# A change to a kernel

A Trainium2 kernel in raw Bass. Each change is traced through the code before it is run; then its result is given, and at the end why.

## The inputs

From the reference program:

~~~python
D_MODEL = 1024
BATCH = 1
SEQ = 512
DEPTH = 1
DEC_BATCH = 8
DEC_SEQ = 16
PAST_LEN = 512
CHUNK = 64
N_MEM = 256
EPS = 1e-6
GDN_HEADS = 4
GDN_DK = 128
GDN_DV = 128
GDN_CONV = 4
GDN_QK = GDN_HEADS * GDN_DK
GDN_V = GDN_HEADS * GDN_DV
GDN_CONV_DIM = 2 * GDN_QK + GDN_V
SC_DIM = 256
SC_GROUPS = 4
SC_CONV = 3
SB_HEADS = 4
SB_DH = 64
SB_W = SB_HEADS * SB_DH
SB_BLOCK = 128
D_MIX = GDN_V + SC_DIM + SB_W
IN_SIZES = (GDN_QK, GDN_QK, GDN_V, GDN_V, GDN_HEADS, GDN_HEADS,
            SC_DIM, SC_DIM, SC_DIM, SB_W, SB_W, SB_W)
D_IN = 2 * GDN_QK + 2 * GDN_V + 2 * GDN_HEADS + 3 * SC_DIM + 3 * SB_W
MEM_HEADS = 4
MEM_DH = 128
MEM_W = MEM_HEADS * MEM_DH
D_FF = 2816
FFN_CONV = 3
kernel_name = "hybrid_streaming_encoder_step"
F32 = jnp.float32
~~~

The reference program's inputs, by name, type and shape:

~~~text
x_prompt: float32 [1, 512, 1024]
x_sample: float32 [8, 16, 1024]
mem_prompt: float32 [1, 256, 1024]
state_gdn: float32 [1, 8, 4, 128, 128]
cache_gdn_conv: float32 [1, 8, 3, 1536]
cache_sc_conv: float32 [1, 8, 2, 256]
cache_sb_k: float32 [1, 8, 512, 4, 64]
cache_sb_v: float32 [1, 8, 512, 4, 64]
cache_mem_k: float32 [1, 8, 256, 4, 128]
cache_mem_v: float32 [1, 8, 256, 4, 128]
cache_ffn_conv: float32 [1, 8, 2, 2816]
norm_mix_g: float32 [1, 1024]
w_in: float32 [1, 1024, 3592]
gdn_conv_w: float32 [1, 4, 1536]
gdn_A_log: float32 [1, 4]
gdn_dt_bias: float32 [1, 4]
gdn_norm_g: float32 [1, 128]
sc_conv_w: float32 [1, 3, 256]
sc_norm_g: float32 [1, 256]
sb_norm_g: float32 [1, 256]
w_mix_out: float32 [1, 1024, 1024]
norm_mem_g: float32 [1, 1024]
mem_in_norm_g: float32 [1, 1024]
w_mq: float32 [1, 1024, 512]
w_mk: float32 [1, 1024, 512]
w_mv: float32 [1, 1024, 512]
mq_norm_g: float32 [1, 128]
mk_norm_g: float32 [1, 128]
w_mo: float32 [1, 512, 1024]
norm_ffn_g: float32 [1, 1024]
w_gate: float32 [1, 1024, 2816]
w_up: float32 [1, 1024, 2816]
ffn_conv_w: float32 [1, 3, 2816]
w_down: float32 [1, 2816, 1024]
~~~

## The kernel

This version passes the check below. Parts that the changes do not touch are left out, as marked.

~~~python
import concourse.bass as bass
from concourse import mybir
from contextlib import ExitStack
import math
F32 = mybir.dt.float32
F32R = mybir.dt.float32r
ALU = mybir.AluOpType
ACT = mybir.ActivationFunctionType
AX = mybir.AxisListType
P = 128
D_MODEL, SEQ, DEC_BATCH, DEC_SEQ, PAST_LEN = 1024, 512, 8, 16, 512
KD = D_MODEL // P
TOK = SEQ + DEC_BATCH * DEC_SEQ
PT = SEQ // P
NT = TOK // P
# ... lines 16 to 22 left out
FT = D_FF // P
# ... lines 24 to 26 left out
PAD = 3
RMAX = 14.0
RING = 6
BLK = 2048
# ... lines 31 to 33 left out
X_PARTS = 4
# ... lines 35 to 58 left out
SEVEN = {"gate": range(2, 11), "up": range(1, 11)}
R5 = R3 + FT * TOK * 4
MEMV = R5 + NT * 2048 + 2 * TOK * 4 + HEADS * N_MEM * 4
def hybrid_step(nc, A, O):
    ctx = ExitStack()
    with ctx:
# ... lines 65 to 121 left out
        wraw = [at(f"wraw{n}", [P, BLK], R2 + BLK * 4 * n) for n in range(3)]
        wlo = [at(f"wlo{n}", [P, BLK], R2 + BLK * 4 * n, F32R) for n in range(3)]
        whi_gate = at("whi_gate", [P, BLK], EARLY + 4096, F32R)
        whi = [at(f"whi{n}", [P, BLK], R2 + BLK * 4 * (3 + n), F32R) for n in range(2)]
# ... lines 126 to 142 left out
        xn2 = [at(f"xn2{n}", [P, D_MODEL], R3 + 34816 + 4096 * n) for n in range(2)]
# ... lines 144 to 158 left out
        lead_hi, lead_lo = [at(f"lead_{n}", [P, LEAD, TOK], R0 + LEAD * TOK * 4 * i, F32R) for i, n in enumerate(("hi", "lo"))]
        first_hi, first_lo = [at(f"first_{n}", [P, FIRST, TOK], EARLY + FIRST * TOK * 4 * i, F32R) for i, n in enumerate(("hi", "lo"))]
# ... lines 161 to 182 left out
        T_AT = {"gate": (R0, R0 + 6144), "up": (RF, at_ones)}
# ... lines 184 to 224 left out
        scst = keep("scst", [P, 2, 18])
        flanes = at("flanes", [P, FT * 19], R5)
        fcw = flanes[:, 0:FT * 3].rearrange("p (a b) -> p a b", b=3)
        cacheF = flanes[:, FT * 3:FT * 19].rearrange("p (a b) -> p a b", b=16)
        fcst = at("fcst", [P, FT, 18], R5 + 1696)
        assert at_r5[0] <= 229344, at_r5[0]
        bank = [ctx.enter_context(nc.psum_tensor(f"bank{b}", [P, 512], F32)) for b in range(8)]
        bank_full = [sem(f"bank_full{b}") for b in range(8)]
        bank_free = [sem(f"bank_free{b}") for b in range(8)]
        w_loaded = [sem(f"w_loaded{n}") for n in range(3)]
        s = {n: sem(n) for n in (
            "eps_ready", "ident_ready", "consts", "small_loaded", "gains_loaded", "w_first", "w_first_lo", *[f"x_loaded{n}" for n in range(X_PARTS)], "ones_ready", "xhi_ready", "xlo_ready", "sqx_ready", "sqs_ready", "rx_ready",
            "hf_ready", "hhi_ready", "hlo_ready", "mrow_loaded", "memT_loaded", "mem_hi", "mem_lo", "mk_rstd", "pz_ready", "rstd_ready", "xn_ready", "h_hi_ready",
            "w_hi_ready", "w_lo_ready", "w_lo_dve", "w8_ready", "add4_ready", "kstep", "conv_done", "cq_zeros", "sig_ready", "silu_done", "sq_ready",
            "l2_ready", "ratio_act", "ratio_ready", "decay_row", "decay_src", "beta_src", "gates", "gates_act", "dif_ready", "dt_ready", "dtu_ready", "small_exp",
            "lt_ready", "xt0_ready", "xb_ready", "xt_zero", "lb_ready", "lm_ready", "kd_ready", *[f"v_cache_loaded{n}" for n in range(DEC_BATCH)],
            *[f"k_cache_loaded{n}" for n in range(DEC_BATCH)], "yb_ready", "apart_zero", "apart_ready", "A_ready", "q_blocks", "past_ready", "st_loaded", "vm_ready", "sqf_ready", "rf_ready", "y_ready",
            "yhi_ready", "ylo_ready", "xres_loaded", "gm_loaded", "f_loaded", "qroot_ready", "qscale_ready",
            "max_ready", "prob_ready", "om_hi", "qz_ready", "ffn_conv", "ffn_silu", "ahi_ready",
            "alo_ready", "out_sb", "out_mk", "out_mv", "out_rows", "out_frows", "out_pstate", "out_sstate",
            "quarters", "s_raw", "s_hi", "s_lo", *[f"t{n}_{k}" for n in ("raw", "hi", "lo") for k in ("gate", "up")],
            "rows_kept", "rows_back", "tap_ready", "out_y", "dve_chain", "act_chain", "pool_chain")}
        def flat(t):
# ... lines 248 to 287 left out
        def on_dve(i):
            return i not in B_OUT[0]
# ... lines 290 to 308 left out
        def seventh(kind, j):
            return j - SEVEN[kind][0] + 1
# ... lines 311 to 314 left out
        def rows(w, k0, nk, c0):
            blocks.append((w[k0 * P:(k0 + nk) * P, c0:c0 + 512].rearrange("(k p) c -> p k c", p=P), nk, 512))
# ... lines 317 to 323 left out
        B_OUT = [[rows(A["w_mix_out"], k, 4, 512 * h) for k in (4, 0)] for h in range(2)]
        B_MK = [rows(A["w_mk"], k, 4, 0) for k in (0, 4)]
        B_MQ = [cols(A["w_mq"], 256 * n) for n in range(2)]
        B_MV = [rows(A["w_mv"], k, 4, 0) for k in (0, 4)]
        B_MO = [[rows(A["w_mo"], 0, 4, 512 * h)] for h in range(2)]
# ... lines 329 to 333 left out
        def wv(t, i):
            _, nk, n = blocks[i]
            if t is whi and i == B_GU[0][0]:
                return whi_gate[:, :].rearrange("p (k c) -> p k c", k=nk)
            return t[i % len(t)][:, 0:nk * n].rearrange("p (k c) -> p k c", k=nk)
# ... lines 339 to 342 left out
        GN = (4, 5, 6, 7, 0, 1, 2, 3)
# ... lines 344 to 359 left out
        def _(pe):
# ... lines 361 to 372 left out
            def step(ins, key):
                ins.then_inc(s["kstep"], 1)
                ksteps[0] += 1
                ends[key] = ("k", ksteps[0])
            def across(name, i, hi, lo, cs=(0, 1), ready=lambda c, k: None):
                lo_cut(pe, i)
                wh, wl = wv(whi, i), wv(wlo, i)
                for c in cs:
                    keys = [(name, c, h) for h in range(2)]
                    bs = [take(k) for k in keys]
                    for k in range(KD):
                        ready(c, k)
                        for w, parts in ((wh, (hi, lo)), (wl, (hi,))):
                            for h in range(2):
                                for a in parts:
                                    ins = T.matmul(bank[bs[h]][:, 0:HALF], w[:, k, c * P:(c + 1) * P],
                                                   a[:, k, h * HALF:(h + 1) * HALF],
                                                   start=(k == 0 and w is wh and a is hi),
                                                   stop=(k == KD - 1 and w is wl))
                                if k == KD - 1 and w is wl:
                                    done(ins, keys[h])
                ends[i] = ("bank", keys[1])
            def across_half(name, i, h):
                lo_cut(pe, i)
                wh, wl = wv(whi, i), wv(wlo, i)
                hs = slice(h * HALF, (h + 1) * HALF)
                for c in range(2):
                    b = take((name, c, h))
                    for k in range(KD):
                        cs = slice(c * P, (c + 1) * P)
                        o = bank[b][:, 0:HALF]
                        T.matmul(o, wh[:, k, cs], hhi[:, k, hs], start=(k == 0), stop=False)
                        T.matmul(o, wh[:, k, cs], hlo[:, k, hs], start=False, stop=False)
                        ins = T.matmul(o, wl[:, k, cs], hhi[:, k, hs], start=False, stop=(k == KD - 1))
# ... lines 407 to 409 left out
            def unit(name, i, c, h, at="bulk", ks=range(KD)):
                if c == 0 and h == 0 and ks[0] == 0:
                    lo_cut(pe, i)
                wh, wl = wv(whi, i), wv(wlo, i)
                hs, cs = slice(h * HALF, (h + 1) * HALF), slice(c * P, (c + 1) * P)
                o = bank[take((name, c, h), at=at) if ks[0] == 0 else use[name, c, h][0]][:, 0:HALF]
                for k in ks:
                    T.matmul(o, wh[:, k, cs], hhi[:, k, hs], start=(k == 0), stop=False)
                    T.matmul(o, wh[:, k, cs], hlo[:, k, hs], start=False, stop=False)
                    ins = T.matmul(o, wl[:, k, cs], hhi[:, k, hs], start=False, stop=(k == KD - 1))
# ... lines 420 to 434 left out
            def down(name, half, blks, left, tiles, ready=None, behind=lambda i: None, cut=lo_cut):
                keys = [(name, half, t) for t in range(tiles)]
                bs = [take(k) for k in keys]
                nk = sum(blocks[i][1] for i in blks)
                k = 0
                for i in blks:
                    cut(pe, i)
                    wh, wl = wv(whi, i), wv(wlo, i)
                    for kk in range(blocks[i][1]):
# ... lines 444 to 449 stand in the diff
                            T.matmul(o, hi[:, t * P:(t + 1) * P], wl[:, kk, :], start=False, stop=False)
                            ins = T.matmul(o, lo[:, t * P:(t + 1) * P], wh[:, kk, :], start=False, stop=(k == nk - 1))
                            if k == nk - 1:
                                done(ins, keys[t])
                        if k < nk - 1:
                            step(ins, (name, half, k))
                        else:
                            ends[(name, half, k)] = ("bank", keys[-1])
# ... lines 458 to 464 stand in the diff
                for i in blks:
                    if ts[0] == 0:
                        lo_cut(pe, i)
                    wh, wl = wv(whi, i), wv(wlo, i)
                    for b, t in zip(bs, ts):
                        tt = slice(t * P, (t + 1) * P)
                        for kk in range(blocks[i][1]):
                            hi, lo = left(half, k + kk)
                            T.matmul(bank[b][:, :], hi[:, tt], wh[:, kk, :], start=(k + kk == 0), stop=False)
                            T.matmul(bank[b][:, :], hi[:, tt], wl[:, kk, :], start=False, stop=False)
                            ins = T.matmul(bank[b][:, :], lo[:, tt], wh[:, kk, :], start=False, stop=(k + kk == nk - 1))
                        if i == blks[-1]:
                            done(ins, (name, half, t))
                    k += blocks[i][1]
                    if ts[-1] == NT - 1:
                        if k < nk:
# ... lines 481 to 486 stand in the diff
                    for g in range(2):
                        last.append(T.transpose(bank[use[outs[g]][0]][:, BLOCK * j:BLOCK * j + BLOCK],
                                                src[half64(g), :], ident[half64(g), half64(g)]))
                for ins, key in zip(last, outs):
                    done(ins, key)
            def turn_rows(kind, n, src, ready):
                pe.wait_ge(s["xn_ready"], ready)
                outs = [(kind, n, g) for g in range(2)]
                for key in outs:
                    take(key)
                turn_halves(outs, [src[:, k * P:(k + 1) * P] for k in range(KD)])
# ... lines 498 to 521 left out
            def turn_probs(n):
# ... lines 523 to 525 left out
                lo = 640 - nb * P
                for g in range((nb + 3) // 4):
                    b = take(("AT", n, g))
                    for j in range(4 * g, min(nb, 4 * g + 4)):
                        ins = T.transpose(bank[b][:, (j % 4) * P:(j % 4 + 1) * P],
                                          att_a[n % DEEP][:, lo + j * P:lo + (j + 1) * P], ident[:, :])
                    done(ins, ("AT", n, g))
            oc = {}
            def values_of_pair(n0, n1, hp, i):
# ... lines 535 to 547 left out
                else:
                    step(ins, ("av", n1))
# ... lines 550 to 570 left out
            def turn_values(n):
# ... lines 572 to 574 left out
                evacuated(pe, ("ov", n))
                ins = T.transpose(bank[oc[2]][:, x * P:(x + 1) * P], ovs[x % 2][:, :], ident[:, :])
                if x == 3:
                    done(ins, ("oc", 2))
                    ends[("av", n)] = ("bank", ("oc", 2))
                else:
                    step(ins, ("av", n))
            pe.wait_ge(s["ones_ready"], 1)
            for n in range(WARM):
# ... lines 584 to 590 stand in the diff
                    lo_cut(pe, B_CK[1])
                if k == 5:
                    pe.wait_ge(s["sqs_ready"], X_PARTS)
                    for g in range(2):
                        b = take(("rx", g), long=True)
                        done(T.matmul(bank[b][:, 0:HALF], ones[:, :], sqx[0][:, 0, g * HALF:(g + 1) * HALF],
                                      start=True, stop=True), ("rx", g))
                if k == 7:
                    pe.wait_ge(s["ident_ready"], 1)
                    pe.wait_ge(s["rx_ready"], 1)
# ... lines 601 to 604 left out
                pe.wait_ge(s["xlo_ready"], k + 1)
            down("ck", 0, B_CK, lambda h, k: (xhi[:, k, :], xlo[:, k, :]), NT, ready_x, cut=lambda eng, i: None)
# ... lines 607 to 627 left out
            def turn_keys():
                for t in range(NT):
                    evacuated(pe, ("ck", 0, t))
                for hp in range(2):
                    for g, ts in enumerate(((0, 1, 2, 3), (4,))):
                        b = take(("kT", hp, g))
                        for j, t in enumerate(ts):
                            ins = T.transpose(bank[b][:, j * P:(j + 1) * P], ckv[:, t, hp * P:(hp + 1) * P], ident[:, :])
                        done(ins, ("kT", hp, g))
            def square_sums():
                pe.wait_ge(s["consts"], 1)
                bs = [take(("l2", h)) for h in range(2)]
                for part in range(2):
                    pe.wait_ge(s["sq_ready"], 4 * part + 4)
                    for h in range(2):
                        for g in range(HEADS):
                            ins = T.matmul(bank[bs[h]][32 * g:32 * g + 32, 0:HALF], pick[:, 32 - part:64 - part],
# ... lines 645 to 656 left out
            for u, (name, i, c, h) in enumerate(UNITS):
# ... lines 658 to 665 left out
                if u not in EVENT_AT:
                    continue
# ... lines 668 to 691 left out
            def key_products(i):
                tt = slice(i * P, (i + 1) * P)
                for name, f0 in (("kk", 4), ("qk", 0)):
# ... lines 695 to 775 left out
            def w_part(i):
                evacuated(pe, ("dX", (LEVELS if i < PT else SAMPLE_LEVELS) - 1, i))
                pe.wait_ge(s["kd_ready"], 1 if i == PT else i + 2)
                b = take(("wT", i))
                kb = smp_kb if i == PT else scr[2 + i % 2]
                for h in range(HEADS):
                    ins = T.matmul(bank[b][:, h * P:(h + 1) * P], kb[:, h, :], XT[i][:, h, :], start=True, stop=True)
                done(ins, ("wT", i))
# ... lines 784 to 789 left out
            def by_sample(b, h, left):
                for b2 in range(2):
                    for p in range(DEC_BATCH // 2):
                        r = slice(32 * p, 32 * p + 32)
                        ins = T.matmul(bank[b][r, h * P:(h + 1) * P], left[:, b2, h, r], stS[:, 2 * p + b2, h, :],
# ... lines 795 to 832 left out
            w_part(PT)
            w_part(0)
            turn_vk(1)
            for i in range(PT):
# ... lines 837 to 848 left out
                if i + 1 < PT:
                    w_part(i + 1)
# ... lines 851 to 878 left out
            def ready_y(h, k):
                if h == 0 and k == 1:
                    sample_states(3)
                if h == 0 and 2 <= k <= 5:
                    group_sum(2 + k)
                pe.wait_ge(s["ylo_ready"], k + 1)
            ring[0] = "out"
            left_y = lambda h, k: (mxhi[:, GN[k], :], mxlo[:, GN[k], :])
# ... lines 887 to 896 stand in the diff
                wh, wl = wv(whi, blks[part]), wv(wlo, blks[part])
                for kk in range(4):
                    k = 4 * part + kk
                    for t in range(2):
                        o, tt = bank[bs[t]][:, :], slice(t * P, (t + 1) * P)
                        T.matmul(o, mhi[:, k, tt], wh[:, kk, :], start=(k == 0), stop=False)
                        T.matmul(o, mhi[:, k, tt], wl[:, kk, :], start=False, stop=False)
                        ins = T.matmul(o, mlo[:, k, tt], wh[:, kk, :], start=False, stop=(k == KD - 1))
                        if k == KD - 1:
                            done(ins, (name, 0, t))
                    if kk < 3:
                        behind(kk)
                if part == 0:
                    step(ins, blks[0])
# ... lines 911 to 917 stand in the diff
            for h in range(2):
                for n, g in turned[NT * h:NT * h + NT]:
                    evacuated(pe, ("norm2", n, g))
                across_half(("mq", 0), B_MQ[0], h)
            across(("mq", 1), B_MQ[1], hhi, hlo, cs=(0,))
            for t in range(2):
                evacuated(pe, ("mk", 0, t))
                b = take(("memkT", t))
# ... lines 926 to 930 left out
            def query_sums(kk):
                if kk == 1:
# ... lines 933 to 949 left out
            memory_rows("mv", B_MV, 0, mv_banks, behind=query_sums)
# ... lines 951 to 1022 left out
            def mem_out(n, *halves):
                evacuated(pe, ("om", n))
                for half in halves or range(2):
                    rows_tiles("mo", half, B_MO[half], lambda h, k: (omhi[:, k, :], omlo[:, k, :]), (n,))
            def turn_norm3(n):
                turn_rows("norm3", n, xn3[n % 2], NT + n + 1)
# ... lines 1029 to 1032 left out
            memory_rows("mv", B_MV, 1, mv_banks)
# ... lines 1034 to 1055 left out
            across_half(("gate", 0), B_GU[0][0], 0)
# ... lines 1057 to 1061 left out
            across_half(("gate", 0), B_GU[0][0], 1)
            across_half(("up", 0), B_GU[0][1], 1)
            def seven(kind, j):
                i, name = gu_block(kind, j), (kind, j)
                lo_cut(pe, i)
                wh, wl = wv(whi, i), wv(wlo, i)
                def product(key, w, a):
                    o = bank[take(key)][:, 0:HALF]
                    for k in range(half_block):
                        T.matmul(o, w[0][:, k, :], a[0][:, k, :], start=(k == 0), stop=False)
                        T.matmul(o, w[0][:, k, :], a[1][:, k, :], start=False, stop=False)
                        ins = T.matmul(o, w[1][:, k, :], a[0][:, k, :], start=False, stop=(k == half_block - 1))
                    done(ins, key)
                def w_part(k, c):
                    return corner(wh, k, c), corner(wl, k, c)
                def t_part(n):
                    return thi[kind][:, n], tlo[kind][:, n]
                def x_part(c, k):
# ... lines 1080 to 1092 stand in the diff
                ends[i] = ("bank", (name, 1, 0))
            for j in range(1, FT // 2):
                for kind in ("gate", "up"):
                    if j in SEVEN[kind]:
                        seven(kind, j)
                    else:
                        across((kind, j), gu_block(kind, j), hhi, hlo)
            def ready_a(h, k):
                pe.wait_ge(s["alo_ready"], FT * h + k + 1)
# ... lines 1102 to 1106 left out
        def _(sp):
            D = sp.dma_start
            def load_w(i):
                if i >= 3:
                    passed(sp, i - 3)
                D(wv(wraw, i), blocks[i][0]).then_inc(w_loaded[i % 3], 16)
            D(gains[:, :, :], A["gains"]).then_inc(s["gains_loaded"], 16)
            D(wv(wraw, 0)[:, 0:2, :], blocks[0][0][:, 0:2, :]).then_inc(s["w_first"], 16)
            for p in range(X_PARTS):
                if p == 1:
                    D(wv(wraw, 0)[:, 2:4, :], blocks[0][0][:, 2:4, :]).then_inc(w_loaded[0], 16)
                D(xT[:, 2 * p:2 * p + 2, :], A["xT"][:, 2 * p:2 * p + 2, :]).then_inc(s[f"x_loaded{p}"], 16)
            load_w(1)
            D(lanes[:, :], A["lanes"]).then_inc(s["small_loaded"], 16)
# ... lines 1121 to 1129 left out
            for i in range(3, B_OUT[0][0]):
# ... lines 1131 to 1151 left out
                if i == B_QKV[1]:
                    for t in range(NT):
                        evacuated(sp, ("ck", 0, t))
# ... lines 1155 to 1161 left out
            for i in B_OUT[0]:
# ... lines 1163 to 1166 left out
            load_w(B_OUT[1][0])
# ... lines 1168 to 1179 left out
            load_w(B_OUT[1][1])
# ... lines 1181 to 1185 left out
            for i in range(B_MK[0], B_MO[0][0] + 1):
                load_w(i)
                if i == B_MQ[1]:
                    D(gffn[:, :], A["norm_ffn_g"].partition_broadcast(P)).then_inc(s["gm_loaded"], 16)
                    for t in range(2):
                        evacuated(sp, ("mk", 0, t))
# ... lines 1192 to 1198 left out
            load_w(B_MO[1][0])
# ... lines 1200 to 1212 left out
            for i in range(B_GU[0][1], B_DN[0][0] + 2):
                if i == B_GU[1][1]:
                    for t in range(NT):
                        for half in range(2):
                            evacuated(sp, ("mo", half, t))
# ... lines 1218 to 1227 left out
            for half in range(2):
                for t in range(NT):
                    evacuated(sp, ("dn", half, t))
                    c = slice(512 * half, 512 * half + 512)
# ... lines 1232 to 1237 left out
        def _(pool):
            G = nc.gpsimd
            chain = [0]
            def link(ins):
                chain[0] += 1
                ins.then_inc(s["pool_chain"], 1)
                pool.wait_ge(s["pool_chain"], chain[0])
            sel = G.affine_select
            upper, lower = half64(0), half64(1)
            G.memset(epsc[:, :], EPS).then_inc(s["eps_ready"], 1)
            G.memset(ones[:, :], 1.0).then_inc(s["ones_ready"], 1)
            link(G.memset(ident[:, :], 0.0))
            sel(out=ident[:, :], in_=ident[:, :], compare_op=ALU.not_equal, fill=1.0, base=0, pattern=[[-1, P]],
                channel_multiplier=1).then_inc(s["ident_ready"], 1)
            def cut_lo(i):
                pool.wait_ge(s["w_hi_ready"], i + 1)
                G.tensor_tensor(wv(wlo, i), wv(wraw, i), wv(whi, i).bitcast(F32), ALU.subtract)\
                    .then_inc(s["w_lo_ready"], 1)
            link(G.memset(w8pad[:, :, :], 0.0))
            pool.wait_ge(s["ident_ready"], 1)
# ... lines 1258 to 1260 left out
            pool.wait_ge(s["small_loaded"], 16)
            G.tensor_copy(w8pad[:, :, 0:8], w8raw[:, :, :]).then_inc(s["w8_ready"], 1)
            pool.wait_ge(s["hhi_ready"], KD)
            for t in range(NT):
                filled(pool, ("ck", 0, t))
# ... lines 1266 to 1313 left out
            G.tensor_scalar(newi[:, :], newm[:, :], -1.0, 1.0, ALU.mult, ALU.add).then_inc(s["consts"], 1)
# ... lines 1315 to 1367 left out
            for i in B_OUT[0]:
# ... lines 1369 to 1391 left out
            def weight_sums(kind, j):
# ... lines 1393 to 1395 left out
                w = wv(wraw, i)
                G.tensor_tensor(t[:, 0], corner(w, 0, 1), corner(w, 0, 0), ALU.subtract)
                G.tensor_tensor(corner(w, 0, 1), corner(w, 1, 1), corner(w, 0, 1), ALU.subtract).then_inc(s["traw_" + kind], 1)
                pool.wait_ge(s["traw_" + kind], 2 * seventh(kind, j) - 1)
# ... lines 1400 to 1403 left out
            for j in SEVEN["gate"]:
                weight_sums("up", j)
        @block.scalar
        def _(act_e):
# ... lines 1408 to 1410 left out
            def link(ins):
                chain[0] += 1
                ins.then_inc(s["act_chain"], 1)
                e.wait_ge(s["act_chain"], chain[0])
            def cut_hi(i):
                e.wait_ge(w_loaded[i % 3], 16 * (i // 3 + 1))
                if i == B_GU[0][0]:
                    filled(e, ("ms", PT, 1))
                elif i >= 2:
                    passed(e, i - 2)
                kind, j = SEVEN_BLOCKS.get(i, (None, 0))
                if kind:
                    e.wait_ge(s["traw_" + kind], 2 * seventh(kind, j) - 1)
                V(wv(whi, i), wv(wraw, i), ACT.Copy).then_inc(s["w_hi_ready"], 1)
                if kind:
                    e.wait_ge(s["traw_" + kind], 2 * seventh(kind, j))
                    V(thi[kind][:, :, :, :], traw[kind][:, :, :, :], ACT.Copy).then_inc(s["thi_" + kind], 1)
# ... lines 1428 to 1436 left out
            e.wait_ge(s["eps_ready"], 1)
            e.wait_ge(s["gains_loaded"], 16)
            def token_hi(p):
                e.wait_ge(s[f"x_loaded{p}"], 16)
                for k in (2 * p, 2 * p + 1):
                    V(xhi[:, k, :], xT[:, k, :], ACT.Copy, scale=gains[:, 0, k:k + 1]).then_inc(s["xhi_ready"], 1)
            def token_square(p):
                if p == 3:
                    e.wait_ge(s["sqs_ready"], 2)
                V(sqx[SQX[p]][:, :, :], xT[:, 2 * p:2 * p + 2, :], ACT.Square).then_inc(s["sqx_ready"], 1)
            token_hi(0)
            e.wait_ge(w_loaded[0], 16)
            V(whi[0][:, BLK // 2:BLK], wraw[0][:, BLK // 2:BLK], ACT.Copy).then_inc(s["w_hi_ready"], 1)
# ... lines 1450 to 1454 left out
            cut_hi(1)
            token_square(2)
            token_square(3)
            cut_hi(B_CQ)
# ... lines 1459 to 1463 left out
            V(rx[:, :], rx[:, :], ACT.Exp, scale=-0.5).then_inc(s["rx_ready"], 1)
# ... lines 1465 to 1470 left out
            for t in range(NT):
                b = filled(e, ("ck", 0, t))
                V(ckv[:, t, :], bank[b][:, :], ACT.Copy, scale=rcol[:, t:t + 1]).then_inc(bank_free[b], 1)
            e.wait_ge(s["small_loaded"], 16)
# ... lines 1475 to 1479 left out
            def gate(ct):
# ... lines 1481 to 1526 left out
            cut_hi(B_SC)
# ... lines 1528 to 1562 left out
            for u, (name, i, c, h) in enumerate(UNITS):
                if c == 0 and h == 0:
                    cut_hi(i + 1)
# ... lines 1566 to 1588 left out
                if h == 1 and ct >= 1:
                    gate(ct - 1)
# ... lines 1591 to 1594 left out
            cut_hi(B_Z[1])
            z_out(0)
            gate(11)
# ... lines 1598 to 1629 left out
            for i in range(NT):
# ... lines 1631 to 1649 left out
                if i == 3:
                    cut_hi(B_SB)
            cut_hi(B_OUT[0][0])
# ... lines 1653 to 1674 left out
            def w_part(i):
                b = filled(e, ("wT", i))
                if i < PT:
                    ins = V(scr[6 + i % 2][:, :, :], quad(b), ACT.Copy, scale=-1.0)
                else:
                    for n in range(2):
                        ins = V(apart(apart_w[:, n, :, :], n), apart(quad(b), n), ACT.Copy, scale=-1.0)
                ins.then_inc(bank_free[b], 1)
# ... lines 1683 to 1700 left out
            w_part(PT)
            w_part(0)
            cut_hi(B_OUT[0][1])
            for i in range(PT):
                vn_part(i)
                if i + 1 < PT:
                    w_part(i + 1)
# ... lines 1708 to 1720 left out
            for n in range(4, 8):
                group_rms(n)
                y_hi(n)
                if n == 5:
                    cut_hi(B_OUT[1][0])
            def square_rows(n, base, name, junk):
                for half in range(2):
                    evacuated(e, (name, half, n))
                link(V(junk[:, :], xres[:, n, :], ACT.Square, accum_out=stat[:, 0, base + n:base + n + 1]))
                rstd(base + n)
            def norm_hi(kind, n):
                hi_part(kind, n, hhi[:, :, n * P:(n + 1) * P])
            cut_hi(B_OUT[1][1])
            e.wait_ge(s["memT_loaded"], 16)
            for k in range(KD):
# ... lines 1736 to 1743 stand in the diff
                    norm_hi("norm2", n - 1)
            cut_hi(B_MQ[0])
            norm_hi("norm2", PT)
            cut_hi(B_MQ[1])
            for t in range(2):
                b = filled(e, ("mk", 0, t))
                for h in range(HEADS):
                    ins = V(junk_mk[:, h, :], bank[b][:, h * P:(h + 1) * P], ACT.Square, scale=stat[:, 2, t:t + 1],
# ... lines 1752 to 1761 left out
            cut_hi(B_MV[0])
# ... lines 1763 to 1768 left out
            cut_hi(B_MV[1])
# ... lines 1770 to 1774 left out
            cut_hi(B_MO[0][0])
# ... lines 1776 to 1792 left out
            def om_part(i):
                b = filled(e, ("om", i))
                V(omhi[:, :, i * P:(i + 1) * P], quad(b), ACT.Copy).then_inc(s["om_hi"], 1)
            def sample_probs_turned():
                e.wait_ge(s["pz_ready"], 1)
                for g in range(2):
                    b = filled(e, ("pT", PT, g))
                    for n in range(2):
                        ins = V(apart(pz[n][:, 2 * g:2 * g + 2, :, :].rearrange("p h n t -> p (h n) t"), n), apart(quad(b), n), ACT.Copy)
# ... lines 1802 to 1807 stand in the diff
                else:
                    sample_probs_turned()
                if i + 2 < NT:
# ... lines 1811 to 1818 stand in the diff
                    cut_hi(B_GU[0][0])
            square_rows(2, 12, "mo", junk3)
            b = filled(e, ("oms", 0))
            V(oms[:, :, :], quad(b), ACT.Copy).then_inc(bank_free[b], 1)
            norm_hi("norm3", 0)
            om_part(PT)
            norm_hi("norm3", 1)
            square_rows(3, 12, "mo", junk3)
            norm_hi("norm3", 2)
            square_rows(4, 12, "mo", junk3)
            cut_hi(27)
            norm_hi("norm3", 3)
            def act_hi(n):
                half, k = divmod(n, FT)
# ... lines 1833 to 1836 left out
                else:
                    passed(e, gu_block("gate", SEVEN["gate"][-1]))
# ... lines 1839 to 1841 left out
            def first_tap(ct):
                t, out, w = cb[ct % 2], act[:, ct, :], fcw[:, ct, 0:1]
                for h in range(2):
                    evacuated(e, (("gate", ct // 2), ct % 2, h))
                first = PAD - 2
                V(fcst[:, ct, 0:2], t[:, PAD + SEQ - 2:PAD + SEQ], ACT.Copy)
                V(fcst[:, ct, 2:].rearrange("p (b t) -> p b t", b=DEC_BATCH), conv_s(t)[:, :, PAD + DEC_SEQ - 2:], ACT.Copy)
                V(out[:, 0:SEQ], t[:, first:first + SEQ], ACT.Copy, scale=w)
                V(out[:, SEQ:TOK].rearrange("p (b t) -> p b t", b=DEC_BATCH), conv_s(t)[:, :, first:first + DEC_SEQ],
# ... lines 1851 to 1854 left out
            for j in range(FT // 2):
                if j in SEVEN["gate"]:
                    first_copy("gate", j, v1)
# ... lines 1858 to 1860 left out
                if j > 0:
                    cut_hi(gu_block("up", j))
                for c in range(2):
                    ct = 2 * j + c
                    if j in SEVEN["gate"]:
                        first_tap(ct)
                        continue
                    if ct >= 2:
                        e.wait_ge(s["ffn_conv"], ct - 1)
                    if ct == 0:
                        for c0 in range(2):
                            conv_half(c0, (("gate", 0), c0, 0), 0)
                        norm_hi("norm3", 4)
                        for c0 in range(2):
                            conv_half(c0, (("gate", 0), c0, 1), 1)
                    elif ct >= 2:
                        to_conv(ct, [(("gate", j), c, h) for h in range(2)])
# ... lines 1878 to 1882 left out
                cut_hi(28 + 2 * j)
# ... lines 1884 to 1887 left out
                if j == 0:
                    filled(e, (("gate", 0), 1, 1))
# ... lines 1890 to 1894 left out
            cut_hi(B_DN[0][1])
            nxt = B_DN[0][0] + 2
            for n in range(LEAD, 2 * FT):
                act_hi(n)
                if n % 4 == 3 and n >= KD and nxt < NB:
                    cut_hi(nxt)
                    nxt += 1
            while nxt < NB:
                cut_hi(nxt)
                nxt += 1
        @block.vector
        def _(dve):
            V = nc.vector
            chain = [0]
            def link(ins):
                chain[0] += 1
                ins.then_inc(s["dve_chain"], 1)
                dve.wait_ge(s["dve_chain"], chain[0])
            def cut_lo(i):
                kind, j = SEVEN_BLOCKS.get(i, (None, 0))
                if kind:
                    dve.wait_ge(s["traw_" + kind], 2 * seventh(kind, j))
                dve.wait_ge(s["w_hi_ready"], i + 1)
                V.tensor_tensor(wv(wlo, i), wv(wraw, i), wv(whi, i).bitcast(F32), ALU.subtract)\
# ... lines 1919 to 1921 left out
            def lo_part(kind, n, hi, lo):
                for g in range(2):
# ... lines 1924 to 1926 left out
                    V.tensor_tensor(lo[:, :, half64(g)], eighths(b), hi[:, :, half64(g)].bitcast(F32), ALU.subtract)\
# ... lines 1928 to 1935 left out
            def token_lo(k):
                dve.wait_ge(s["xhi_ready"], k + 1)
                V.scalar_tensor_tensor(out=xlo[:, k, :], in0=xT[:, k, :], scalar=gains[:, 0, k:k + 1],
                                       in1=xhi[:, k, :].bitcast(F32), op0=ALU.mult, op1=ALU.subtract).then_inc(s["xlo_ready"], 1)
            def square_sum(p):
                dve.wait_ge(s["sqx_ready"], p + 1)
                t = sqx[SQX[p]]
                ins = V.tensor_tensor(t[:, 0, :], t[:, 0, :], t[:, 1, :], ALU.add)
                if p > 0:
                    link(ins)
                    dve.wait_ge(s["sqs_ready"], p)
                    ins = V.tensor_tensor(sqx[0][:, 0, :], sqx[0][:, 0, :], t[:, 0, :], ALU.add)
                ins.then_inc(s["sqs_ready"], 1)
            first = BLK // 2
            dve.wait_ge(s["w_first"], 16)
            link(V.tensor_copy(whi[0][:, 0:first], wraw[0][:, 0:first]))
            V.tensor_tensor(wlo[0][:, 0:first], wraw[0][:, 0:first], whi[0][:, 0:first].bitcast(F32), ALU.subtract)\
                .then_inc(s["w_first_lo"], 1)
            dve.wait_ge(s["gains_loaded"], 16)
            token_lo(0)
            token_lo(1)
            dve.wait_ge(s["w_hi_ready"], 1)
            V.tensor_tensor(wlo[0][:, first:BLK], wraw[0][:, first:BLK], whi[0][:, first:BLK].bitcast(F32), ALU.subtract)\
                .then_inc(s["w_lo_dve"], 1)
            token_lo(2)
            square_sum(0)
            token_lo(3)
# ... lines 1963 to 1969 left out
            dve.wait_ge(s["rx_ready"], 1)
# ... lines 1971 to 1992 left out
            def conv(t, out, w, taps, state, npads, taken=None):
                first = PAD + 1 - taps
                ts, os = conv_s(t), out[:, SEQ:TOK].rearrange("p (b t) -> p b t", b=DEC_BATCH)
# ... lines 1996 to 1998 left out
                else:
                    V.tensor_copy(state[:, 0:keep_n], t[:, PAD + SEQ - keep_n:PAD + SEQ])
                    V.tensor_copy(state[:, keep_n:].rearrange("p (b t) -> p b t", b=DEC_BATCH),
                                  ts[:, :, PAD + DEC_SEQ - keep_n:])
                for k in range(1 if taken else 0, taps):
                    a, bb = t[:, first + k:first + k + SEQ], ts[:, :, first + k:first + k + DEC_SEQ]
# ... lines 2005 to 2050 left out
            def weights(n):
# ... lines 2052 to 2059 left out
                if kind == "s":
                    c = 96 - 32 * x
                    if x == 0:
                        dve.wait_ge(s["consts"], 1)
# ... lines 2064 to 2133 left out
            def turn_blocks(i, first=True):
                if first:
# ... lines 2136 to 2138 left out
            for i in range(NT):
# ... lines 2140 to 2148 left out
                b = filled(dve, ("kk", i))
# ... lines 2150 to 2152 left out
                evacuated(dve, ("kk", i))
# ... lines 2154 to 2174 left out
            for n, (l, i) in enumerate(LM_ORDER):
# ... lines 2176 to 2182 left out
                if l < last_level(i):
                    V.tensor_tensor(XTb[i][:, :, :], XTb[i][:, :, :], packed(b), ALU.subtract).then_inc(bank_free[b], 1)
                    evacuated(dve, ("dX", l, i))
                    turn_blocks(i, first=False)
                    continue
# ... lines 2188 to 2251 left out
            for h in range(HEADS):
# ... lines 2253 to 2255 left out
                if h == 1:
                    cut_lo(B_OUT[1][0])
            def add_res(name, half, t):
                b = filled(dve, (name, half, t))
                c = slice(512 * half, 512 * half + 512)
                V.tensor_tensor(xres[:, t, c], xres[:, t, c], bank[b][:, :], ALU.add).then_inc(bank_free[b], 1)
            def scaled_rows(kind, n, base, g, xn):
                evacuated(dve, ({"norm2": "out", "norm3": "mo"}[kind], 1, n))
                dve.wait_ge(s["rstd_ready"], {"norm2": 1, "norm3": 1 + NT}[kind] + n)
# ... lines 2265 to 2272 left out
            for n in range(NT):
                add_res("out", 0, n)
                if n == 2:
                    cut_lo(B_OUT[1][1])
            dve.wait_ge(s["gm_loaded"], 16)
            dve.wait_ge(s["mem_hi"], 1)
            for k in range(KD):
                ins = V.scalar_tensor_tensor(out=mlo[:, k, :], in0=memT[:, k, :], scalar=gains[:, 1, k:k + 1],
# ... lines 2281 to 2287 stand in the diff
                    cut_lo(B_MK[1])
                scaled_rows("norm2", n, 7, gmem, xn2)
                if n >= 1:
                    norm_lo("norm2", n - 1)
            cut_lo(B_MQ[0])
            norm_lo("norm2", PT)
            for n in range(2):
                ins = V.memset(qz[n][:, :, :], 0.0)
            ins.then_inc(s["qz_ready"], 1)
            cut_lo(B_MQ[1])
            for t in range(2):
# ... lines 2299 to 2301 left out
                b = filled(dve, ("mk", 0, t))
# ... lines 2303 to 2342 left out
            cut_lo(B_MO[0][0])
            soft_norm(0)
            for i in range(NT):
                if i + 1 < NT:
                    if i == 0:
                        for t in range(2):
                            b = filled(dve, ("mv", 0, t))
                            V.tensor_scalar(memv[:, t, :], bank[b][:, :], stat[:, 2, t:t + 1], None, ALU.mult)\
                                .then_inc(bank_free[b], 1)
                    soft_norm(i + 1)
                if i + 2 < NT:
                    soft_max(i + 2)
                if i >= 1:
# ... lines 2356 to 2362 stand in the diff
                    dve.wait_ge(s["out_mk"], 16)
                    dve.wait_ge(s["out_mv"], 16)
                if i >= 3:
                    scaled_rows("norm3", i - 3, 12, gffn, xn3)
                if i == 3:
                    cut_lo(B_GU[0][0])
            norm_lo("norm3", 0)
            om_part(PT)
            scaled_rows("norm3", 2, 12, gffn, xn3)
# ... lines 2372 to 2384 left out
            def act_lo(n):
                half, k = divmod(n, FT)
                dve.wait_ge(s["ahi_ready"], n + 1)
                hi, lo = act_slots(n)
                V.tensor_tensor(lo, act[:, k, :], hi.bitcast(F32), ALU.subtract).then_inc(s["alo_ready"], 1)
# ... lines 2390 to 2409 left out
            def weight_sums(kind, j):
# ... lines 2411 to 2413 left out
                if kind == "gate" and seventh(kind, j) == 1:
                    dve.wait_ge(s["rows_kept"], 16)
                w = wv(wraw, i)
                V.tensor_tensor(t[:, 0], corner(w, 0, 1), corner(w, 0, 0), ALU.subtract)
                V.tensor_tensor(corner(w, 0, 1), corner(w, 1, 1), corner(w, 0, 1), ALU.subtract).then_inc(s["traw_" + kind], 1)
                dve.wait_ge(s["traw_" + kind], 2 * seventh(kind, j) - 1)
                link(V.tensor_tensor(t[:, 1], corner(w, 1, 1), t[:, 0], ALU.subtract))
                V.tensor_tensor(t[:, 2], corner(w, 1, 0), t[:, 1], ALU.subtract).then_inc(s["traw_" + kind], 1)
            def weight_sums_lo(kind, j):
                dve.wait_ge(s["thi_" + kind], seventh(kind, j))
# ... lines 2424 to 2457 left out
            def gate_conv(ct):
                for h in range(2):
                    evacuated(dve, (("gate", ct // 2), ct % 2, h))
                taken = ct - 2 * SEVEN["gate"][0] + 1 if ct // 2 in SEVEN["gate"] else None
                conv(cb[ct % 2], act[:, ct, :], fcw[:, ct, :], 3, fcst[:, ct, :], 2, taken).then_inc(s["ffn_conv"], 1)
            def gate_rest(j):
                name = ("gate", j)
# ... lines 2465 to 2473 left out
                if j + 1 in SEVEN["gate"]:
                    weight_sums("gate", j + 1)
# ... lines 2476 to 2478 left out
            for j in range(FT // 2):
                if j in SEVEN["gate"]:
                    add_p6(("gate", j), v1, v2)
                if j > 0:
                    cut_lo(gu_block("up", j))
                if j in SEVEN["gate"]:
                    add_p7(("gate", j), v2, v3)
                if j in SEVEN["up"] and j not in SEVEN["gate"]:
                    weight_sums_lo("up", j)
                if j in SEVEN["gate"]:
                    gate_rest(j)
                else:
# ... lines 2491 to 2493 left out
                    if j + 1 in SEVEN["gate"]:
                        weight_sums("gate", j + 1)
# ... lines 2496 to 2500 left out
                if j + 1 in SEVEN["gate"]:
                    weight_sums_lo("gate", j + 1)
# ... lines 2503 to 2561 left out
def _rows(a, first):
    r = a.transpose(2, 1, 0).reshape(a.shape[2], -1)
    n = r.shape[1]
    return r[0:first].reshape(1, 1, first, n), r[first:].reshape(1, 8, first, n)
def kernel(**inputs):
# ... lines 2567 to 2573 left out
    for name, a in given.items():
        arrays[f"in_{name}"] = _np.ascontiguousarray(a)
        A[name] = nc.dram_tensor(f"in_{name}", a.shape, F32, kind="ExternalInput").ap()
# ... lines 2577 to 2581 left out
    for name, first in (("gdn_conv", 3), ("sc_conv", 2), ("ffn_conv", 2)):
        o["p_" + name], o["s_" + name] = _rows(o[name], first)
# ... lines 2584 to 2586 left out
~~~

## The check

Each version is built for the chip and then run in the instruction-level simulator with its race detector on. The run must end, and the outputs must be finite and agree with the reference within bounds. A version can fail by a data race, a semaphore race, a deadlock, NaN or inf, wrong values, a read of memory that it has not written, or a refusal by the build. The simulator fills memory that was never written with NaN and refuses most reads of bytes that still belong to an earlier tile.

## Change 1, to the kernel above

~~~diff
--- before.py
+++ after.py
@@ -444,6 +444,18 @@
                         if ready:
                             ready(half, k)
                         hi, lo = left(half, k)
+                        if name == "ck" and k == 0:
+                            for t in range(tiles):
+                                T.matmul(bank[bs[t]][:, :], hi[:, t * P:(t + 1) * P], wh[:, kk, :], start=True, stop=False)
+                            pe.wait_ge(s["w_first_lo"], 1)
+                            for t in range(tiles):
+                                T.matmul(bank[bs[t]][:, :], hi[:, t * P:(t + 1) * P], wl[:, kk, :], start=False, stop=False)
+                            pe.wait_ge(s["xlo_ready"], 1)
+                            for t in range(tiles):
+                                ins = T.matmul(bank[bs[t]][:, :], lo[:, t * P:(t + 1) * P], wh[:, kk, :], start=False, stop=False)
+                            step(ins, (name, half, k))
+                            k += 1
+                            continue
                         for t in range(tiles):
                             o = bank[bs[t]][:, :]
                             T.matmul(o, hi[:, t * P:(t + 1) * P], wh[:, kk, :], start=(k == 0), stop=False)
@@ -458,7 +470,7 @@
                         k += 1
                     ends[i] = ends[(name, half, k - 1)]
                     behind(i)
-            def rows_tiles(name, half, blks, left, ts):
+            def rows_tiles(name, half, blks, left, ts, behind=None):
                 bs = [take((name, half, t)) for t in ts]
                 k = 0
                 nk = sum(blocks[i][1] for i in blks)
@@ -481,6 +493,8 @@
                             step(ins, i)
                         else:
                             ends[i] = ("bank", (name, half, NT - 1))
+                    if behind and k < nk:
+                        behind()
             def turn_halves(outs, srcs):
                 for j, src in enumerate(srcs):
                     last = []
@@ -584,7 +598,9 @@
                 T.matmul(bank[7][:, 0:P], ones[:, :], ones[:, :], start=True, stop=True)
             def ready_x(h, k):
                 if k == 0:
-                    pe.wait_ge(s["w_first_lo"], 1)
+                    pe.wait_ge(s["w_hi_ready"], 1)
+                    pe.wait_ge(s["xhi_ready"], 1)
+                    return
                 if k == 2:
                     lo_cut(pe, B_CK[0])
                 if k == 4:
@@ -887,10 +903,10 @@
             down("out", 0, B_OUT[0], left_y, NT, ready_y)
             ring[0] = "tail"
             rows_tiles("out", 1, B_OUT[1], left_y, (0, 1))
-            for n in range(2, NT):
-                rows_tiles("out", 1, B_OUT[1], left_y, (n,))
-                for t in ((0, 1) if n == 2 else (n - 1,)):
-                    turn_rows("norm2", t, xn2[t % 2], t + 1)
+            rows_tiles("out", 1, B_OUT[1], left_y, (2,))
+            for t in range(2):
+                turn_rows("norm2", t, xn2[t % 2], t + 1)
+            rows_tiles("out", 1, B_OUT[1], left_y, (3, 4), behind=lambda: turn_rows("norm2", 2, xn2[0], 3))
             pe.wait_ge(s["mem_lo"], 1)
             def memory_rows(name, blks, part, bs, behind=lambda kk: None):
                 lo_cut(pe, blks[part])
@@ -911,7 +927,8 @@
                 else:
                     ends[blks[1]] = ("bank", (name, 0, 1))
             mk_banks = [take(("mk", 0, t)) for t in range(2)]
-            memory_rows("mk", B_MK, 0, mk_banks)
+            memory_rows("mk", B_MK, 0, mk_banks,
+                        behind=lambda kk: turn_rows("norm2", 3, xn2[1], 4) if kk == 0 else None)
             memory_rows("mk", B_MK, 1, mk_banks,
                         behind=lambda kk: turn_rows("norm2", PT, xn2[PT % 2], NT) if kk == 0 else None)
             turned = [(n, g) for n in range(NT) for g in range(2)]
@@ -1080,13 +1097,17 @@
                     return quarter(hhi, c, k), quarter(hlo, c, k)
                 def s_part(n):
                     return shi[n], slo[n]
+                first = kind == "gate" and seventh(kind, j) == 1
                 product((name, "p1"), w_part(0, 0), x_part(0, 0))
+                if first:
+                    product((name, 0, 0), w_part(1, 0), x_part(0, 1))
                 pe.wait_ge(s["tlo_" + kind], seventh(kind, j))
                 pe.wait_ge(s["s_lo"], 4)
                 product((name, "p6"), t_part(1), s_part(1))
                 product((name, "p7"), w_part(0, 1), s_part(2))
                 product((name, "p5"), t_part(0), s_part(0))
-                product((name, 0, 0), w_part(1, 0), x_part(0, 1))
+                if not first:
+                    product((name, 0, 0), w_part(1, 0), x_part(0, 1))
                 product((name, 0, 1), t_part(2), x_part(1, 1))
                 product((name, 1, 0), w_part(1, 1), s_part(3))
                 use[name, 1, 1] = use[name, 1, 0] if kind == "up" else use[name, "p5"]
@@ -1736,8 +1757,9 @@
                 ins = V(mhi[:, k, :], memT[:, k, :], ACT.Copy, scale=gains[:, 1, k:k + 1])
             ins.then_inc(s["mem_hi"], 1)
             for n in range(NT):
+                if n == PT - 1:
+                    cut_hi(B_MK[0])
                 if n == PT:
-                    cut_hi(B_MK[0])
                     cut_hi(B_MK[1])
                 square_rows(n, 7, "out", junk2)
                 if n >= 1:
@@ -1802,6 +1824,7 @@
                     ins.then_inc(bank_free[b], 1)
             soft(0)
             soft(1)
+            cut_hi(B_MO[1][0])
             for i in range(NT):
                 if i < PT:
                     prob_turned(i)
@@ -1811,8 +1834,6 @@
                     soft(i + 2)
                 if i >= 1:
                     om_part(i - 1)
-                if i == 1:
-                    cut_hi(B_MO[1][0])
                 if i >= 3:
                     square_rows(i - 3, 12, "mo", junk3)
                 if i == 3:
@@ -2281,7 +2302,7 @@
                                              in1=mhi[:, k, :].bitcast(F32), op0=ALU.mult, op1=ALU.subtract)
             ins.then_inc(s["mem_lo"], 1)
             for n in range(NT):
-                if n == PT:
+                if n == PT - 1:
                     cut_lo(B_MK[0])
                 add_res("out", 1, n)
                 if n == PT:
@@ -2356,7 +2377,7 @@
                     om_part(i - 1)
                 if i >= 2:
                     add_mem(i - 2)
-                if i == 1:
+                if i == 0:
                     cut_lo(B_MO[1][0])
                 if i == 2:
                     dve.wait_ge(s["gm_loaded"], 32)
~~~

### Trace

1. The hunks, in order.
- `down`, "ck", k == 0: three passes over five tiles, with `w_first_lo` and `xlo_ready` waits between them, then `step` and `continue`. It touches five PSUM banks, `whi[0]`, `wlo[0]`, `xhi` and `xlo`.
- `rows_tiles`: a `behind` callback after each block but the last.
- `ready_x`, k == 0: the `w_first_lo` wait becomes `w_hi_ready` ≥ 1 and `xhi_ready` ≥ 1, then returns.
- The out tail: tiles 3 and 4 are taken together, with the turn of norm2 row 2 between blocks.
- `memory_rows("mk", B_MK, 0)`: the turn of row 3 goes behind kk == 0.
- `seven`: in the first gate group, product (0,0) comes before the `tlo_`/`s_lo` waits.
- ACT: `cut_hi(B_MK[0])` moves from n == 4 to n == 3, and `cut_hi(B_MO[1][0])` moves before the loop.
- DVE: `cut_lo(B_MK[0])` at n == 3, and `cut_lo(B_MO[1][0])` at i == 0.

2. PSUM accumulation in the first hunk. Each bank b gets `start=True` over 512 columns, then two matmuls with `start=False`. The groups lie in five different banks. The Trainium skill's PSUM page says that a first matmul clears the bits of its own bank only, so interleaving five groups is legal. At k = 1 the old path resumes with `start=(k == 0)` False and `stop` on k == 7. Sums are the same three products as before. The `step` increments `kstep` once per k, as the old branch did, and `k += 1` precedes `continue`. Counts hold.

3. What does the first pass at k = 0 read? It reads `hi` = `xhi[:, 0, :]` and `wh[:, 0, :]`. With `wh = wv(whi, 0)` and `whi` two deep, block 0 is `whi[0]`, viewed as 4 by 512. So kk = 0 is columns 0 to 511 of `whi[0]`.

4. Who writes `xhi[:, 0, :]`? ACT does, in `token_hi(0)`, whose first V increments `xhi_ready` to 1. The new wait `xhi_ready` ≥ 1 covers that exactly.

5. Who writes columns 0 to 511 of `whi[0]`? ACT's copy for block 0 is `V(whi[0][:, BLK // 2:BLK], ...).then_inc(s["w_hi_ready"], 1)`, which is columns 1024 to 2047, so kk = 2 and 3. The first half comes from DVE: `link(V.tensor_copy(whi[0][:, 0:first], wraw[0][:, 0:first]))` with `first = BLK // 2` = 1024. That copy increments `dve_chain` only. The next DVE instruction, the subtract into `wlo[0][:, 0:first]`, increments `w_first_lo`.

6. Does `w_hi_ready` ≥ 1 imply the DVE copy? The first increment comes from ACT's second-half copy. Before it, ACT's printed waits are `eps_ready` (Pool), `gains_loaded` (DMA), `x_loaded0` (DMA) and `w_loaded[0]` (DMA of k = 2, 3). None of them is set by DVE. DVE waits for `w_first`, a separate DMA semaphore. The lines 1428 to 1436 are not printed; a DVE wait there is not visible.

7. Does PE have another edge to DVE before this read? The printed start is `ones_ready` (Pool), the warm matmuls into bank 7, then the definition of `ready_x` and the call of `down`. `cut` is the empty lambda for "ck", so `lo_cut(pe, B_CK[0])` does not happen until k == 2. The `take` calls are for banks not yet used by other work. `pe.wait_ge(s["w_first_lo"], 1)` now stands after the five matmuls that read `wh`. In the old text it stood before them, and being on the instruction after the linked copy it covered that copy too. So that order is lost.

8. Could DMA arrival order close it? `w_first` is issued before `w_loaded[0]`, so the DVE copy probably starts sooner. The skill's DMA page says that DMAs have no FIFO completion order; and even a landed DMA says nothing of DVE having finished its copy. PE reads `whi[0][:, 0:512]` and DVE writes it with no semaphore path between them. This is a data race on SBUF, on every schedule for a detector that follows ordering.

9. The two later passes. `wl[:, 0, :]` is `wlo[0][:, 0:512]`, written by the DVE subtract that gives `w_first_lo`; PE waits for it. `lo` waits for `xlo_ready` ≥ 1 from `token_lo(0)`. Both close. At k = 1, `wh[:, 1, :]` also lies in DVE's half, but by then `w_first_lo` has been waited for.

10. The out tail. For tiles (3, 4), after block `B_OUT[1][0]`, k = 4 < 8, so `turn_rows("norm2", 2, xn2[0], 3)` runs. Its `xn_ready` ≥ 3 needs `scaled_rows` of n = 2, which needs tile 2's bank, done earlier. ACT at n = 3 does `cut_hi(B_MK[0])`, which needs block i-2 = `B_OUT[1][0]` passed; its `step` comes before the `behind`. ACT's `square_rows(2)` precedes that cut, so no cycle is seen. The second block's call is skipped because k = 8. `turn_rows` for row 3 needs tile 3 complete, which precedes `memory_rows`.

11. DVE's `cut_lo(B_MK[0])` at n = 3 needs ACT's cut. ACT reaches it after `norm_hi("norm2", 1)`, whose turn PE issues before tiles (3, 4). This closes.

12. `seven`: for the first gate group `w_part(1, 0)` reads `corner(wh, 1, 0)`, while `lo_cut(pe, i)` still precedes it, and `x_part(0, 1)` is `hhi`/`hlo`. `weight_sums` overwrites only corners (0,1) as printed. The bank ring effects lie in left-out lines.

13. `cut_hi(B_MO[1][0])` now waits, before the i loop, for the block two earlier to be passed, which would be `B_MV[1]`. Lines 951 to 1055 of PE are partly missing, so whether PE reaches it without `prob_turned(0)` cannot be settled. It comes far later than step 7 in any case.

14. Weighing: the certain fault is step 7, at the first real matmul: PE reads DVE's half of `whi[0]` behind a semaphore that covers only ACT's half. A possible stall at step 13 is later and unproved. The forecast is a data race.

Verdict before the run: it fails with a data race (chance of passing: 5 in 100).

### Result

The version failed with a data race.

~~~text
RaceCondition: Single-core race (core 0)
READ(whi0_189) without proper synchronization with prior op WRITE(whi0_189) which is DVE instruction #3, but this READ is only synchronized with DVE instructions through #0.
Prior Instruction I-9460 : DVE TensorCopy wait:S[w_first]>=16 out=[dt.float32r@whi0_189_set:[[2048, 128], [1, 1024]]] in=[dt.float32@wraw0_182_set:[[2048, 128], [1, 1024]]]  update:S[dve_chain]++1
Current Instruction I-337 :  PE Matmult wait:S[xhi_ready]>=1 out=[dt.float32@bank0_set:[[512, 128], [1, 512]]] in=[dt.float32r@whi0_189_set:[[2048, 128], [1, 512]], dt.float32r@xhi_201_set:[[5120, 128], [1, 128]]] start_tensor_calc=True stop_tensor_calc=False tile_size=(128, 128) tile_position=(0, 0) 
~~~

## Trying a fix

Step 7 found it: instruction I-337 reads `whi0` columns 0 to 511 without an edge to I-9460, DVE instruction #3, which writes columns 0 to 1023. A repair must signal that copy separately, before `wlo`; counting it in `w_first_lo` keeps the early pass and adds no semaphore.

~~~diff
--- before.py
+++ after.py
@@ -448,5 +448,5 @@
                             for t in range(tiles):
                                 T.matmul(bank[bs[t]][:, :], hi[:, t * P:(t + 1) * P], wh[:, kk, :], start=True, stop=False)
-                            pe.wait_ge(s["w_first_lo"], 1)
+                            pe.wait_ge(s["w_first_lo"], 2)
                             for t in range(tiles):
                                 T.matmul(bank[bs[t]][:, :], hi[:, t * P:(t + 1) * P], wl[:, kk, :], start=False, stop=False)
@@ -599,5 +599,5 @@
             def ready_x(h, k):
                 if k == 0:
-                    pe.wait_ge(s["w_hi_ready"], 1)
+                    pe.wait_ge(s["w_first_lo"], 1)
                     pe.wait_ge(s["xhi_ready"], 1)
                     return
@@ -1970,5 +1970,6 @@
             first = BLK // 2
             dve.wait_ge(s["w_first"], 16)
-            link(V.tensor_copy(whi[0][:, 0:first], wraw[0][:, 0:first]))
+            V.tensor_copy(whi[0][:, 0:first], wraw[0][:, 0:first]).then_inc(s["w_first_lo"], 1)
+            dve.wait_ge(s["w_first_lo"], 1)
             V.tensor_tensor(wlo[0][:, 0:first], wraw[0][:, 0:first], whi[0][:, 0:first].bitcast(F32), ALU.subtract)\
                 .then_inc(s["w_first_lo"], 1)
~~~

The copy now raises `w_first_lo` to 1, which PE awaits before its first pass; the subtract, itself behind a DVE wait for 1, raises it to 2 before the `wl` pass. The second increment is ordered after the counted one, so neither wait races. ACT's half stays covered by `lo_cut` at k == 2. The risks are a left-out waiter on the old count and a stall from the moved `cut_hi(B_MO[1][0])`; both look less likely than a pass. Chance of passing: 77 in 100.

The patched version passed the check.

The pass confirms that counting the copy in `w_first_lo` closes the race in the simulator; the patched version was not run on a chip. It cures the fault and gives up no part of the change: the first pass still precedes the `wl` products. "A repair must signal that copy separately" is too strong: the copy already raised `dve_chain`. That `lo_cut` covers ACT's half rests on left-out lines.

## Why change 1 failed

The rule comes from the message and the code: a read needs a semaphore path to another engine's write of the bytes it reads. Before the change, `pe.wait_ge(s["w_first_lo"], 1)` stood ahead of the k = 0 products and, through the subtract behind the linked copy, covered DVE's half. On a chip the engines synchronize only through semaphores, as the Trainium skill's architecture page says, so PE could multiply stale weights; harm is possible, not run.

The trace in hindsight. The forecast was right, by the right cause; steps 5 to 7 decided it. Step 6 left a doubt over unprinted ACT lines, and the message settles it: no such path ordered the read after the copy. Step 13 left open a stall over `cut_hi(B_MO[1][0])`, and step 12 left the bank ring to unprinted lines; the patched version changes neither place and passed, so neither stopped the run in the simulator. Step 8's remark that the copy probably starts sooner is a guess, and the finding does not rest on it.

To carry over. When a wait is moved behind part of the work it guarded, list every write it covered, including earlier writes on the same engine. When two engines fill halves of one buffer, check that the new semaphore belongs to the half that is read.
